# A change to a kernel

A Trainium2 kernel in raw Bass. Each change is traced through the code before it is run; then its result is given, and at the end why.

## The inputs

From the reference program:

~~~python
D_MODEL = 1024
BATCH = 1
SEQ = 512
DEPTH = 2
MEM_LEN = 256
Q_BLOCK = 128
MAX_GROUPS = 8
N_BRANCHES = 4
BRANCH_WIDTH = 256
MLA_HEADS = 4
MLA_NOPE = 64
MLA_ROPE = 32
MLA_V = 64
MLA_Q_RANK = 384
MLA_KV_RANK = 256
ROPE_THETA = 10000.0
SB_HEADS = 4
SB_HEAD_DIM = 64
FOX_HEADS = 4
FOX_HEAD_DIM = 64
MEM_HEADS = 4
MEM_HEAD_DIM = 64
MERGE_RANK = 128
RMS_EPS = 1e-6
LN_EPS = 1e-5
DEEPNORM_ALPHA = (2 * DEPTH) ** 0.25
DEEPNORM_BETA = (8 * DEPTH) ** -0.25
IN_SPLITS = (
    MLA_Q_RANK,
    MLA_KV_RANK,
    MLA_ROPE,
    3 * SB_HEADS * SB_HEAD_DIM,
    3 * FOX_HEADS * FOX_HEAD_DIM,
    FOX_HEADS,
    MEM_HEADS * MEM_HEAD_DIM,
    N_BRANCHES * BRANCH_WIDTH,
    MERGE_RANK,
)
IN_WIDTH = sum(IN_SPLITS)
HEAD_DIM = 64
GRID_W = 64
NQ_A = 4
NKV_A = 2
NQ_B = 4
NKV_B = 2
NH_C = 4
NQ_D = 4
NKV_D = 2
DIFF_DIM = HEAD_DIM // 2
BRANCH_W = 4 * HEAD_DIM
D_MIX = 4 * BRANCH_W
WINDOW = 128
NA_KH = 8
NA_KW = 16
EPS = 1e-6
NEG_INF = -1e30
_drawn_inputs = setup_inputs
def setup_inputs(seed=0):
    out = dict(first_inputs(seed))
    for name, value in second_inputs(seed + 1).items():
        if name != "x":
            out[name + "_2"] = value
    return out
def setup_inputs(seed=0):
    import zlib
    import numpy as np
    out = dict(_drawn_inputs(seed))
    spreads = {}
    factors = {'mem': 5.462,
     'mla_q_norm': 8.0,
     'mla_w_qb': 4.766,
     'mla_kv_norm': 8.0,
     'mla_w_kvb': 3.329,
     'fox_forget_bias': 3.524,
     'w_mem_kv': 5.187,
     'norm_g_2': 4.154,
     'qn_a_2': 8.0,
     'kn_a_2': 8.0,
     'sink_b_2': 8.0,
     'rpb_c_2': 8.0,
     'lam_q2_2': 4.734,
     'lam_k2_2': 8.0,
     'subln_d_2': 8.0,
     'final_g_2': 2.779}
    for name, (base, spread) in spreads.items():
        noise = np.random.default_rng([zlib.crc32(name.encode()), seed]).standard_normal(out[name].shape)
        drawn = base * np.exp(spread * noise) if base else spread * noise
        out[name] = __import__('jax').numpy.asarray(drawn.astype(out[name].dtype))
    for name, factor in factors.items():
        out[name] = (out[name] * factor).astype(out[name].dtype)
    return out
~~~

## The kernel

This version passes the check below. Parts that the changes do not touch are left out, as marked.

~~~python
import functools
import itertools
from contextlib import ExitStack
import numpy as np
import concourse.bass as bass
import concourse.mybir as mybir
F32 = mybir.dt.float32
F32R = mybir.dt.float32r
I32 = mybir.dt.int32
ALU = mybir.AluOpType
ACT = mybir.ActivationFunctionType
AXX = mybir.AxisListType.X
# ... lines 13 to 26 left out
def constants():
    parts = []
    at = 0
    def put(name, a):
        nonlocal at
        a = np.asarray(a, np.float32)
        if a.shape[0] < P:
            a = np.concatenate([a, np.zeros((P - a.shape[0], a.shape[1]), np.float32)])
        CONST_COLS[name] = (at, at + a.shape[1])
        at += a.shape[1]
        parts.append(a)
# ... lines 38 to 44 left out
    put("one", np.ones((P, 1)))
# ... lines 46 to 54 left out
    put("ones", np.ones((P, P)))
# ... lines 56 to 92 left out
    def __init__(self, sem, step=1):
        self.sem, self.step, self.n, self.values = sem, step, 0, {}
    def mark(self, *keys, ends=()):
        self.n += self.step
        for k in keys:
            self.values[k] = self.n
        for use in ends:
            use.ended[self] = self.n
        return self.step
    def at(self, key):
        return self.values.get(key, 0)
class Counted:
    def then_inc(self, sem, n):
        return self
    def wait_ge(self, sem, n):
        return self
# ... lines 109 to 117 left out
    def wait_ge(self, signal, value):
        if self.seen.get(signal, 0) < value:
            self.seen[signal] = value
            self.e.wait_ge(signal.sem, value)
class Use:
    def __init__(self, slot, before):
        self.slot, self.before, self.ended = slot, before, {}
    def free(self):
        return self.before.ended.items() if self.before else ()
# ... lines 127 to 139 left out
def give(*uses):
    for u in uses:
        u.slot.busy, u.slot.since = False, next(GIVEN)
# ... lines 143 to 148 left out
BEFORE = {"sb": "mem", "fox": "mla", "D": "A", "C": "B"}
# ... lines 150 to 167 left out
def cost_of(s):
# ... lines 169 to 184 left out
    if k in ("dqk", "squares", "rope1", "rope2", "qsquares", "dsquares"):
        return 860
    return 0
def weights_in_order():
# ... lines 189 to 201 left out
    for l in range(2):
        for br, o in (("A", 0), ("B", 768), ("D", 2560), ("C", 1536)):
            names = ["q", "k", "v", "g"] if br == "C" else ["q", "kv", "g"]
# ... lines 205 to 215 left out
def plan(known):
    steps, measured, table = [], {}, [None]
    def put(kind, **at):
        sets = FUNCTIONS.get(kind)
        if sets and table[0] not in sets:
            table[0] = sets[0]
            steps.append(Step("set", name=sets[0]))
        if kind == "table" and at["n"] == 12:
            table[0] = LOGS
        steps.append(Step(kind, **at))
        return steps[-1]
# ... lines 227 to 229 left out
    TM, TA = Ring([Slot(i) for i in range(3)]), Ring([Slot(i) for i in range(3, 6)])
# ... lines 231 to 270 left out
    def wdone(j):
        last = next(s for s in reversed(steps) if s.kind == "mm" and s["j"] == j)
        last.a["done"] = True
    def pieces(ks, end, stop, **at):
        for k in range(len(ks)):
            over = k + 1 >= len(ks)
            put("mm", ks=ks[k:k + 1], k0=ks[0], row=FIRST_ROW.get(WEIGHTS[at["j"]][0], 0), first=at["start"] and k == 0, last=end and over, stop=stop and over,
# ... lines 278 to 285 left out
        yield from pieces(ks, end, stop, start=start, mode=mode, j=j, c0=c0, c1=c1, act=act, n=n, tile=tile, b=b, off=off)
# ... lines 287 to 336 left out
    def run(g):
        last = None
        for x in g:
            if x is not None:
                last = x
        return last
# ... lines 343 to 412 left out
        before, late, spaced = None, None, 0
# ... lines 414 to 441 left out
    def attention_in_pairs(l, br, front, finish):
        us, finish = finish
        sm, rt, tt, ob = {}, {}, {}, {}
        halfway = br in ("C", "fox")
# ... lines 446 to 500 left out
    def stick_pair(l, br, c, ii, sm, rt):
# ... lines 502 to 509 left out
        def items(first):
            ready = now() + 5000
            second = sticks(1)
            yield first, ready
# ... lines 514 to 554 left out
            if now() >= ready or f > LEAD:
                ready = step(tail)
            else:
                fills()
        while f < LEAD:
            fills()
        f0, m, ready, span = f, 0, 0, max(total_f - LEAD - SPARE.get(tag[0], 8000), 1)
        while True:
            if ready is not None and now() >= ready and (f - f0) * total_m >= m * span:
                t = now()
                ready = step(main)
                m += now() - t
            elif not fills():
                break
        def counted():
            n, r = m, ready
            while r is not None:
                yield r
                t = now()
                r = step(main)
                n += now() - t
            measured[tag] = n, f
        return counted()
    def finish_main(tail):
        rest_of(tail)
        GR[0] = ALL
    def chain(*gens):
        for g in gens:
            yield from g
    def advance_all(gens):
        for g in reversed(gens):
            next(g, None)
        tick()
    def finish(chains):
        gens = [chain(*c) for c in chains]
        while gens:
            for g in list(gens):
                if next(g, g) is g:
                    gens.remove(g)
            tick()
    def proj_fm(name, l, br, part, ep, wide):
        w = wnext(name)
        for c in range(2):
            b = yield from gemm("fm", w, 128 * c, 128 * c + 128, ("x", ep), range(8))
            put("head", l=l, br=br, part=part, c=c, b=b, wide=wide)
            give(b)
            yield
        wdone(w)
    def proj_tok(name, l, br, ep):
        w = wnext(name)
        for i in range(4):
            b = yield from gemm("tok", w, 0, 256, ("x", ep), range(8), tile=i)
            put("value", l=l, br=br, i=i, b=b)
            give(b)
            yield
        wdone(w)
    def mem_features(l):
        for i in range(2):
            run(features(f"mem{l}", i, X0))
        give(*X0)
    def mem_parts(l):
        for n in range(2):
            w = wnext(f"mkv{n}")
            for c in range(2):
                if n == 0:
                    b = drain(gemm("fm", w, 128 * c, 128 * c + 128, ("mem", l), range(8), n=256))
                else:
                    b = drain(gemm("tok", w, 0, 256, ("mem", l), range(8), tile=c))
                put("mkv", l=l, n=n, c=c, b=b)
                give(b)
                if c:
                    wdone(w)
                yield
    def mla_proj(l, box):
        sq = []
        def take_tile(w, c0):
            b = yield from gemm("fm", w, c0, c0 + 128, ("x", l), range(8))
            tm = TM.take()
            put("raw", l=l, n=len(sq), b=b, tm=tm)
            give(b)
# ... lines 635 to 644 stand in the diff
            tn = TN.take()
            put("normed", l=l, b=b, tm=tm, tn=tn, dim=dim, grp=grp, gain=gain)
            give(b, tm, tn)
            ready = now() + 5000
            for _ in range(40):
                if now() < ready:
                    yield
            put("normhi", l=l, grp=grp)
        w = wnext("cq0")
        yield from take_tile(w, 0)
        yield from take_tile(w, 128)
        wdone(w)
        w = wnext("cq1")
        yield from take_tile(w, 0)
        b = yield from gemm("fm", w, 128, 256, ("x", l), range(8))
        wdone(w)
        put("rawcopy", l=l, n=3, b=b)
        give(b)
        norm_q = normed((0, 1, 2), 384, "qn")
        next(norm_q)
        sq.append(TM.take())
        put("rawsquare", l=l, n=3, tm=sq[3])
        yield
        w = wnext("ckr")
        yield from take_tile(w, 0)
        next(norm_q, None)
        b = yield from gemm("fm", w, 128, 256, ("x", l), range(8))
        put("krope", l=l, b=b)
        give(b)
        rest_of(norm_q)
        wdone(w)
        norm_kv = normed((3, 4), 256, "kvn")
        next(norm_kv)
        yield
        g0 = gate("g0", l, "mla", l)
        for x in g0:
            if x is not None:
                box["u"] = x
            next(norm_kv, None)
            yield
        rest_of(norm_kv)
        w = wnext("qb")
        for c in range(2):
            b = yield from gemm("fm", w, 128 * c, 128 * c + 128, ("nq", l), range(3))
            put("qnope", l=l, c=c, b=b)
            give(b)
            tick()
            yield
        def turn_rope(part, src):
            b, t2 = GR[0].take(), TM.take()
            put("rope1", l=l, part=part, src=src, b=b, tm=t2)
            give(b, t2)
        b = yield from gemm("fm", w, 256, 384, ("nq", l), range(3))
        tm = TM.take()
        put("qb", l=l, b=b, tm=tm)
        give(b)
        wdone(w)
        turn_rope("k", None)
        yield
        w = wnext("kvb")
        for c in range(2):
            b = yield from gemm("fm", w, 128 * c, 128 * c + 128, ("nkv", l), range(2))
            put("knope", l=l, c=c, b=b)
            give(b)
            tick()
            yield
        turn_rope("q", tm)
        give(tm)
        for i in range(4):
            b = yield from gemm("kvv", w, 256, 512, ("nkv", l), range(2), tile=i)
            put("mlav", l=l, i=i, b=b)
            give(b)
            tick()
            yield
        wdone(w)
        e_ = TM.take()
        put("foxgate", l=l, e=e_)
        give(e_)
    def gate_into(box, name, br, l):
        for x in gate(name, l, br, l):
# ... lines 725 to 741 left out
    def merge_term(l, m, n, w, k0, c0, first):
        b = yield from gemm("up", w, c0, c0 + 128, ("mr", l), (k0 + 2,))
        tm = TM.take()
# ... lines 745 to 748 left out
        put("mterm", l=l, m=m, n=n, b=b, tm=tm, first=first)
# ... lines 750 to 785 left out
    for l in range(2):
# ... lines 787 to 874 left out
        if l:
# ... lines 876 to 884 left out
            first = first_pieces(2, late)
# ... lines 886 to 921 left out
    def project(l, br, box, opening=((None, None), ((), ()))):
# ... lines 923 to 940 left out
        if br == "C":
# ... lines 942 to 963 left out
        tm = TM.take()
# ... lines 965 to 981 left out
    def put_pair(n, b, l, br, sides):
        tm = TM.take()
        sq = TA.take() if br == "A" else None
        put("pair", l=l, br=br, n=n, b=b, tm=tm, sq=sq)
        give(b)
        sides.append(behind(n, l, br, tm, sq))
    def behind(n, l, br, tm, sq):
# ... lines 989 to 993 left out
        if br == "A":
            b = GR[0].take()
            put("qsquares", l=l, n=n, b=b, sq=sq)
            yield
            tn = TN.take()
            put("qnormed", l=l, n=n, b=b, sq=sq, tn=tn, src=tm)
            give(b, tn, sq)
# ... lines 1001 to 1043 left out
    for l in range(2):
        box, tail = {}, iter(())
        run(project(l, "A", box, first))
        first = {}
# ... lines 1048 to 1065 left out
        def part(i, m, k, b=None):
            fresh = b is None
            return drain(gemm("tok2", first["w"], 512 * m, 512 * m + 512, ("yc", l, k), (k,), tile=i, b=b, start=fresh))
        for n, br in enumerate("ABDC"):
            u, turned = box["u"], box.get("vturn")
            box = {}
            fill = project(l, "ABDC"[n + 1], box) if br != "C" else out_partial(l, tail, box)
# ... lines 1073 to 1079 left out
            else:
                att = attention_in_pairs(l, br, softmax_pair, out_gated(u, {"A": 0, "B": 2, "C": 6}[br]))
# ... lines 1082 to 1089 left out
        first["w"] = wnext("wo2b")
# ... lines 1091 to 1122 left out
        wdone(first["w"])
        if l == 0:
            first = first_pieces(3, late)
# ... lines 1126 to 1140 left out
def build(nc, ctx, a, out):
# ... lines 1142 to 1165 left out
    def C(name, p0=0, p1=P):
        lo, hi = CONST_COLS[name]
        return cst[p0:p1, lo:hi]
# ... lines 1169 to 1171 left out
    def bank(use):
        return banks[use.slot.i][:, :]
    def tm(use):
        return tmp[:, use.slot.i, :]
# ... lines 1176 to 1183 left out
    n_head = CONST_COLS["ones"][0]
# ... lines 1185 to 1211 left out
    QKV = {"mem": (narrow(setB, 3072)[0], mk, mv), "mla": (*narrow(setA, 4096)[0:2], wide_a[2]), "sb": narrow(setB, 3072),
           "fox": wide_a, "A": paired(setA), "B": paired(setB), "C": narrow(setB, 2048), "D": paired(setA)}
# ... lines 1214 to 1233 left out
    w_hi, a_hi, a_copy, a_att, a_turn, a_fn = (signal(n) for n in ("w_hi", "a_hi", "a_copy", "a_att", "a_turn", "a_fn"))
    w_lo, a_lo, v_copy, v_att, v_turn, v_fn = (signal(n) for n in ("w_lo", "a_lo", "v_copy", "v_att", "v_turn", "v_fn"))
# ... lines 1236 to 1252 left out
    def pieces_of(j):
# ... lines 1254 to 1261 left out
        if j >= FIRST2:
            src = a["w_in_2"][l]
            if name[0] == "C" or name.endswith("kv"):
# ... lines 1265 to 1278 left out
        at = {"ckr": [(0, 512, 128), (128, 2208, 32), (160, 2208, 32), (192, 640, 32), (224, 640, 32)],
              "qb": [(64 * h, 96 * h, 64) for h in range(4)] + [(256 + 32 * h, 96 * h + 64, 32) for h in range(4)],
              "kvb": [(64 * h + 256 * r, 128 * h + 64 * r, 64) for r in range(2) for h in range(4)]}
# ... lines 1282 to 1289 left out
    def tensor_program(e):
# ... lines 1291 to 1296 left out
        def act_ready(act, k, upto):
# ... lines 1298 to 1316 left out
            elif what == "yc":
                w.wait_ge(y_lo, y_lo.at(("out", act[1], "C", act[2])))
# ... lines 1319 to 1334 left out
        for s in STEPS:
# ... lines 1336 to 1338 left out
            elif k == "feat":
# ... lines 1340 to 1355 left out
                for q in range(4):
                    c = 128 * (4 * half + q)
                    t = e.transpose(bank(b)[:, 128 * q:128 * q + 128], src[:, c:c + 128], C("ident"))
                t.then_inc(feat.sem, feat.mark(b, ("feat", ep, i, half), ends=s["src"]))
            elif k == "mm":
                j, b, mode, n, tile = s["j"], s["b"], s["mode"], s["n"], s["tile"]
                c0, c1, act = s["c0"], s["c1"], s["act"]
                if s["first"]:
# ... lines 1364 to 1369 left out
                for q in s["ks"]:
# ... lines 1371 to 1393 left out
                    start = s["first"] and q == s["ks"][0]
# ... lines 1395 to 1398 left out
                if s["last"] or s["done"]:
                    t.then_inc(gemm.sem, gemm.mark(*([b] if s["last"] else []), *([("w", j)] if s["done"] else [])))
# ... lines 1401 to 1415 left out
                        t.then_inc(logit.sem, logit.mark(b))
            elif k == "qk":
                l, br, c, i = s["l"], s["br"], s["c"], s["i"]
                lo, hi = keys_of(br, i)
                heads_ready(l, br)
                for b in s["b"]:
                    for g, v in b.free():
                        w.wait_ge(g, v)
                q_, k_, _ = QKV[br]
                ti, tk = slice(128 * i, 128 * i + 128), slice(128 * lo, 128 * hi)
                for half, b in enumerate(s["b"]):
                    r = slice(64 * half, 64 * half + 64)
                    if br in ("A", "B"):
                        lhs, rhs = q_[r, c, ti], k_[r, tk]
                    elif br == "fox":
                        lhs, rhs = q_[:, 2 * c + half, ti], k_[:, 2 * c + half, tk]
                    else:
                        lhs, rhs = q_[r, c, ti], k_[r, c, tk]
                    t = e.matmul(bank(b)[:, 0:128 * (hi - lo)], lhs, rhs, start=True, stop=br != "mla")
                    if br != "mla":
                        t.then_inc(logit.sem, logit.mark(b))
                if br == "mla":
                    for half, b in enumerate(s["b"]):
                        r = slice(64 + 32 * half, 96 + 32 * half)
                        t = e.matmul(bank(b)[:, 0:128 * (hi - lo)], q_rope[r, c, ti], k_rope[r, tk], start=False, stop=True,
                                     tile_position=(64 + 32 * half, 0))
                        t.then_inc(logit.sem, logit.mark(b))
            elif k == "dqk":
                l, c, i = s["l"], s["c"], s["i"]
                heads_ready(l, "D")
                for b in s["b"]:
                    for g, v in b.free():
                        w.wait_ge(g, v)
                q_, k_, _ = QKV["D"]
                for r, b in enumerate(s["b"]):
                    rr = slice(32 * r, 32 * r + 32)
                    t = e.matmul(bank(b), q_[rr, c, 128 * i:128 * i + 128], k_[rr, :], start=True, stop=True,
                                 tile_position=(32 * r, 0))
                    t.then_inc(logit.sem, logit.mark(b))
            elif k == "turn":
                br, i, b, p = s["br"], s["i"], s["b"], s["e"]
                lo, hi = keys_of(br, i)
                for g, v in b.free():
                    w.wait_ge(g, v)
                if br == "D":
                    w.wait_ge(v_att, v_att.at(("mixed", p)))
                elif br == "sb":
                    w.wait_ge(v_att, v_att.at(("sticks", p)))
                else:
                    w.wait_ge(a_att, a_att.at(("exp", p)))
                for j in range(hi - lo):
                    c = slice(128 * j, 128 * j + 128)
                    t = e.transpose(bank(b)[:, c], probs(p)[:, c], C("ident"))
                t.then_inc(turned.sem, turned.mark(b, ends=(p,)))
            elif k == "rturn":
                b = s["b"]
                for g, v in b.free():
                    w.wait_ge(g, v)
                w.wait_ge(v_att, v_att.at(("recip", s["rt"])))
                for i in range(4):
                    c = slice(128 * i, 128 * i + 128)
                    t = e.transpose(bank(b)[:, c], tm(s["rt"])[:, c], C("ident"))
                t.then_inc(aux.sem, aux.mark(b, ends=(s["rt"],)))
            elif k == "pv":
                l, br, c, ih, b = s["l"], s["br"], s["c"], s["ih"], s["b"]
                v_ = QKV[br][2]
                if br in PAIRED:
                    w.wait_ge(v_copy, v_copy.at(("vturn", l, br)))
                for g, v in b.free():
                    w.wait_ge(g, v)
                w.wait_ge(v_turn, v_turn.at((s["t"][0], 1)))
                w.wait_ge(a_turn, a_turn.at((s["t"][1], 1)))
                spans = output_spans(br, ih)
                for n, (j, lo, hi) in enumerate(spans):
                    for half in range(2):
                        vc = 64 * (half if br in PAIRED else 2 * c + half)
                        t = e.matmul(bank(b)[64 * half:64 * half + 64, lo:hi], v_[:, j, vc:vc + 64],
                                     turns(s["t"][half])[:, j, lo - 256 * ih:hi - 256 * ih], start=ih == 0 and n == 0,
                                     stop=n == len(spans) - 1, skip_group_check=True)
                t.then_inc(heado.sem, heado.mark(b, *([("heado", l, br, c)] if ih else []), ends=s["t"]))
# ... lines 1496 to 1506 stand in the diff
                w.wait_ge(d_tail, d_tail.at("tail"))
                for g, v in b.free():
                    w.wait_ge(g, v)
                if s["part"] == "k":
                    w.wait_ge(v_copy, v_copy.at(("krope", s["l"])))
                    src = kp
                else:
                    w.wait_ge(v_copy, v_copy.at(("qb", s["src"])))
                    src = tm(s["src"])
                t = e.matmul(bank(b), C("rot16"), src, start=True, stop=True)
                t.then_inc(aux.sem, aux.mark(b))
            elif k == "rope2":
                b = s["b"]
                for g, v in b.free():
                    w.wait_ge(g, v)
                w.wait_ge(a_copy, a_copy.at(("pair", s["src"])))
                t = e.matmul(bank(b), C(ROT[s["br"]][0]), tm(s["src"]), start=True, stop=True)
                t.then_inc(aux.sem, aux.mark(b))
            elif k in ("qsquares", "dsquares"):
                b = s["b"]
                for g, v in b.free():
                    w.wait_ge(g, v)
                sq = s["sq"] if k == "qsquares" else s["ta"]
                w.wait_ge(a_fn, a_fn.at(("square", sq)))
                t = e.matmul(bank(b), C("bones"), tm(sq), start=True, stop=True)
                t.then_inc(aux.sem, aux.mark(b))
            elif k == "vturn":
                b = s["b"]
                for g, v in b.free():
                    w.wait_ge(g, v)
                w.wait_ge(a_copy, a_copy.at(("vcopy", s["tm"])))
                for i in range(4):
                    c = slice(128 * i, 128 * i + 128)
                    t = e.transpose(bank(b)[:, c], tm(s["tm"])[:, c], C("ident"))
                t.then_inc(feat.sem, feat.mark(b, ends=(s["tm"],)))
    def scalar_program(e):
        w = Waits(e)
        def act(o, i, f, scale=1.0, bias=None, **kw):
            return e.activation(o, i, f, bias=C("zero", 0, i.shape[0]) if bias is None else bias, scale=scale, **kw)
        for s in STEPS:
            k = s.kind
            if k == "begin":
                for i in range(2):
                    t = e.dma_start(xres[:, i, :], a["x"][0][128 * i:128 * i + 128, :])
                    t.then_inc(d_x[i].sem, d_x[i].mark("x"))
                e.preload_act_table_set(LOGS)
                w.wait_ge(d_cst, d_cst.at("head"))
            elif k == "set":
                e.preload_act_table_set(s["name"])
            elif k == "cast":
                j, c = s["j"], s["c"]
                c0, c1 = 512 * c, min(512 * c + 512, WEIGHTS[j][1] * WEIGHTS[j][2])
                if j:
                    w.wait_ge(d_w[j % 2], d_w[j % 2].at(j))
                else:
                    w.wait_ge(d_first[c // 2], d_first[c // 2].at("w"))
                w.wait_ge(gemm, gemm.at(("w", j - 2)))
                e.copy(wh[:, j % 2, c0:c1], wr[:, j % 2, c0:c1]).then_inc(w_hi.sem, w_hi.mark((j, c)))
            elif k == "feat":
                ep, i, half, b = s["ep"], s["i"], s["half"], s["b"]
                w.wait_ge(feat, feat.at(b))
                if ep in (1, 2):
                    w.wait_ge(gemm, gemm.at(LAST_READ["m", ep - 1, i]))
                elif ep == 3:
                    w.wait_ge(gemm, gemm.at(LAST_READ["x", 2]))
                elif ep == "mem1":
                    w.wait_ge(gemm, gemm.at(LAST_READ["y", 0]))
                dst = (yh if ep in MEMS else xh)[:, 4 * half:4 * half + 4, 128 * i:128 * i + 128]
                t = e.copy(dst, bank(b).rearrange("p (k c) -> p k c", k=4))
                t.then_inc(a_hi.sem, a_hi.mark(b))
            elif k == "table" and s["n"] == 12:
                w.wait_ge(v_fn, v_fn.at(("table", 12)))
                act(sin1, ang, ACT.Sin).then_inc(a_fn.sem, a_fn.mark())
                act(red, ang, ACT.Sin, scale=0.5).then_inc(a_fn.sem, a_fn.mark("sines"))
                e.preload_act_table_set("natural_log_exp_and_others")
            elif k == "lambdas":
                w.wait_ge(v_fn, v_fn.at("lamred"))
                act(ls[:, 0:4], ls[:, 0:4], ACT.Exp).then_inc(a_fn.sem, a_fn.mark("lambdas"))
            elif k == "head" and s["part"] == "q":
                l, br, c, b = s["l"], s["br"], s["c"], s["b"]
# ... lines 1587 to 1639 left out
            elif k in ("raw", "rawsquare"):
# ... lines 1641 to 1647 left out
                act(tm(s["tm"]), raw(s["n"]), ACT.Square).then_inc(a_fn.sem, a_fn.mark(("square", s["tm"])))
            elif k == "rroot":
# ... lines 1650 to 1652 left out
                act(tm(s["tm"]), bank(s["b"]), ACT.Ln, 1.0 / s["dim"], C("eps6")).then_inc(a_fn.sem, a_fn.mark())
                w.wait_ge(a_fn, a_fn.n)
                act(tm(s["tm"]), tm(s["tm"]), ACT.Exp, -0.5).then_inc(a_fn.sem, a_fn.mark(("root", s["tm"])))
            elif k == "normhi":
                for n in s["grp"]:
# ... lines 1658 to 1669 left out
            elif k == "foxgate":
# ... lines 1671 to 1678 left out
                act(e_, e_, ACT.Ln, bias=C("one", 0, 36)).then_inc(a_fn.sem, a_fn.mark(("foxgate", s["l"])))
# ... lines 1680 to 1724 left out
            elif k == "norm_x" and s["n"] == 0:
                l, i, st = s["l"], s["i"], stats[:, s["i"], :]
                w.wait_ge(v_fn, v_fn.at(("aggr", l, i)))
                act(st[:, 26:27], st[:, 25:26], ACT.Ln, 1.0, C("eps5")).then_inc(a_fn.sem, a_fn.mark())
                w.wait_ge(a_fn, a_fn.n)
                act(st[:, 26:27], st[:, 26:27], ACT.Exp, -0.5).then_inc(a_fn.sem, a_fn.mark(("lnroot", l, i)))
            elif k == "rms1":
# ... lines 1732 to 1743 left out
                act(st[:, 32:33], st[:, 30:31], ACT.Ln, 1.0 / D, C("eps6")).then_inc(a_fn.sem, a_fn.mark())
# ... lines 1745 to 1809 left out
            elif k == "pair":
# ... lines 1811 to 1822 left out
                for g, v in s["sq"].free():
                    w.wait_ge(g, v)
                t = act(tm(s["sq"]), bank(s["b"]), ACT.Square)
                t.then_inc(a_fn.sem, a_fn.mark(("square", s["sq"]), ends=(s["b"],)))
            elif k == "qnormed":
                w.wait_ge(aux, aux.at(s["b"]))
                x = tm(s["sq"])
                act(x, bank(s["b"]), ACT.Ln, 1.0 / 64, C("eps6")).then_inc(a_fn.sem, a_fn.mark())
                w.wait_ge(a_fn, a_fn.n)
                act(x, x, ACT.Exp, -0.5).then_inc(a_fn.sem, a_fn.mark(("root", s["sq"])))
# ... lines 1833 to 1850 left out
            elif k == "dgate":
# ... lines 1852 to 1854 left out
                act(tm(s["ta"]), tmpz[:, :], ACT.Square).then_inc(a_fn.sem, a_fn.mark(("square", s["ta"])))
            elif k == "dsquares":
                w.wait_ge(aux, aux.at(s["b"]))
                x = tm(s["ta"])
                act(x, bank(s["b"]), ACT.Ln, 1.0 / 64, C("eps6")).then_inc(a_fn.sem, a_fn.mark())
# ... lines 1860 to 1866 left out
    def vector_program(e):
        w = Waits(e)
        def newton_wide(o, b, dim, tn, *key):
# ... lines 1870 to 1872 left out
            t = e.scalar_tensor_tensor(x, bank(b), dim * 1e-6, o, ALU.add, ALU.mult)
# ... lines 1874 to 1877 left out
            e.scalar_tensor_tensor(o, x, 1.5, o, ALU.add, ALU.mult).then_inc(v_fn.sem, v_fn.mark(*key, ends=(tn,)))
            w.wait_ge(v_fn, v_fn.n)
        def newton(rs, var, scale, eps, x, y, root):
            e.tensor_scalar(y, var, -0.5 * scale, -0.5 * eps, ALU.mult, ALU.add).then_inc(v_fn.sem, v_fn.mark())
# ... lines 1882 to 1885 left out
            e.scalar_tensor_tensor(rs, x, 1.5, rs, ALU.add, ALU.mult).then_inc(v_fn.sem, v_fn.mark())
# ... lines 1887 to 1894 left out
        for s in STEPS:
# ... lines 1896 to 1901 left out
                c0, c1 = 512 * c, min(512 * c + 512, WEIGHTS[j][1] * WEIGHTS[j][2])
                w.wait_ge(w_hi, w_hi.at((j, c)))
                t = e.tensor_tensor(wl[:, j % 2, c0:c1], wr[:, j % 2, c0:c1], wh[:, j % 2, c0:c1].bitcast(F32), ALU.subtract)
                t.then_inc(w_lo.sem, w_lo.mark((j, c)))
            elif k == "feat":
                ep, i, half, b = s["ep"], s["i"], s["half"], s["b"]
                w.wait_ge(a_hi, a_hi.at(b))
                at = (slice(None), slice(4 * half, 4 * half + 4), slice(128 * i, 128 * i + 128))
                h_, l_ = (yh, yl) if ep in MEMS else (xh, xl)
                t = e.tensor_tensor(l_[at], bank(b).rearrange("p (k c) -> p k c", k=4), h_[at].bitcast(F32), ALU.subtract)
                t.then_inc(a_lo.sem, a_lo.mark(("feat", ep, i, half), ends=(b,)))
            elif k == "table":
                n = s["n"]
                magic = float(1.5 * 2 ** 23)
                if n == 0:
                    w.wait_ge(d_pos, d_pos.at("pos"))
                    e.tensor_copy(pos, pos_i).then_inc(v_fn.sem, v_fn.mark())
                    w.wait_ge(v_fn, v_fn.n)
                    e.tensor_scalar(ang, pos, C("invf"), None, ALU.mult).then_inc(v_fn.sem, v_fn.mark())
                w.wait_ge(v_fn, v_fn.n)
                if n < 12:
                    period = TWO_PI * (1 << 22, 1 << 11, 1)[n // 4]
                    if n % 4 == 0:
                        t = e.tensor_scalar(kk, ang, float(np.float32(1 / period)), magic, ALU.mult, ALU.add)
                        t.then_inc(v_fn.sem, v_fn.mark())
                        w.wait_ge(v_fn, v_fn.n)
                        e.tensor_scalar(kk, kk, magic, None, ALU.subtract).then_inc(v_fn.sem, v_fn.mark())
                    else:
                        c = parts_of(period)[n % 4 - 1]
                        t = e.scalar_tensor_tensor(ang, kk, -c, ang, ALU.mult, ALU.add)
                        t.then_inc(v_fn.sem, v_fn.mark())
                else:
                    t = e.tensor_scalar(ang, ang, 3.1415925, -3.1415925, ALU.min, ALU.max)
                    t.then_inc(v_fn.sem, v_fn.mark(("table", 12)))
                    w.wait_ge(a_fn, a_fn.at("sines"))
                    e.tensor_tensor(red, red, red, ALU.mult).then_inc(v_fn.sem, v_fn.mark())
                    w.wait_ge(v_fn, v_fn.n)
                    t = e.tensor_scalar(cos1, red, -2.0, 1.0, ALU.mult, ALU.add)
                    t.then_inc(v_fn.sem, v_fn.mark("tables"))
            elif k == "lambdas":
                w.wait_ge(d_tail, d_tail.at("tail"))
                e.tensor_copy(identr[:, :], C("ident")).then_inc(v_fn.sem, v_fn.mark())
                e.tensor_copy(strict[:, :], C("strict")).then_inc(v_fn.sem, v_fn.mark("masks"))
                w.wait_ge(d_par, d_par.at("par"))
                w.wait_ge(d_lam, d_lam.at("lam"))
                for l in range(2):
                    for f in range(2):
                        x = lamt[:, l, 2 * f, :]
                        e.tensor_tensor(x, x, lamt[:, l, 2 * f + 1, :], ALU.mult).then_inc(v_fn.sem, v_fn.mark())
                        w.wait_ge(v_fn, v_fn.n)
                        t = e.tensor_reduce(ls[:, 2 * l + f:2 * l + f + 1], x, AXX, ALU.add)
                        t.then_inc(v_fn.sem, v_fn.mark("lamred"))
                w.wait_ge(a_fn, a_fn.at("lambdas"))
                for l in range(2):
                    li = 0.8 - 0.6 * float(np.exp(-0.3 * l))
                    x, one = lam[:, l:l + 1], slice(l, l + 1)
                    e.tensor_tensor(x, ls[:, 2 * l:2 * l + 1], ls[:, 2 * l + 1:2 * l + 2], ALU.subtract).then_inc(
                        v_fn.sem, v_fn.mark())
                    w.wait_ge(v_fn, v_fn.n)
                    e.tensor_scalar(x, x, -1.0, -li, ALU.mult, ALU.add).then_inc(v_fn.sem, v_fn.mark())
                    e.tensor_scalar(sub[:, one], pcol(f"sub{l}"), 0.5 * (1.0 - li), None, ALU.mult).then_inc(v_fn.sem, v_fn.mark())
                    e.tensor_scalar(qna8[:, one], pcol(f"qna{l}"), 0.125, None, ALU.mult).then_inc(v_fn.sem, v_fn.mark())
                    e.tensor_scalar(nsink[:, l, :], pcol(f"sink{l}", n=4), -1.0, None, ALU.mult).then_inc(
                        v_fn.sem, v_fn.mark("lambdas"))
            elif k == "value" and s["i"] % 2 == 0:
                l, br, i, b = s["l"], s["br"], s["i"], s["b"]
                w.wait_ge(gemm, gemm.at(b))
                w.wait_ge(heado, heado.at(("heado", l, BEFORE[br], 1)))
                t = e.tensor_copy(QKV[br][2][:, i, :], bank(b)[:, 0:256])
                t.then_inc(v_copy.sem, v_copy.mark(("value", l, br, i), ends=(b,)))
            elif k == "gate":
                c, b = s["c"], s["b"]
                w.wait_ge(a_fn, a_fn.at(("gate", s["u"], c)))
                x = gated(s["u"])[:, c, :]
                t = e.scalar_tensor_tensor(x, x, 1.0, bank(b), ALU.add, ALU.mult)
                t.then_inc(v_fn.sem, v_fn.mark(("gate", s["u"], c), ends=(b,)))
            elif k == "mkv" and s["n"] == 1:
                l, c, b = s["l"], s["c"], s["b"]
                w.wait_ge(gemm, gemm.at(b))
                if l:
# ... lines 1982 to 1987 stand in the diff
                w.wait_ge(a_fn, a_fn.at(("root", s["tm"])))
                newton_wide(x, s["b"], s["dim"], s["tn"])
                v_fn.values[("sums", s["b"])] = v_fn.n
                for q, n in enumerate(s["grp"]):
                    t = e.scalar_tensor_tensor(raw(n), raw(n), pcol(f"{s['gain']}{l}", q), x, ALU.mult, ALU.mult)
                    t.then_inc(v_fn.sem, v_fn.mark(("normed", l, n), ends=(s["tm"],)))
            elif k == "krope":
                l = s["l"]
                w.wait_ge(gemm, gemm.at(s["b"]))
                w.wait_ge(d_par1, d_par1.at("par"))
                t = e.tensor_scalar(fz[:, :], bank(s["b"])[0:36, :], pcol(f"fb{l}", 0, 0, 36), None, ALU.add)
                t.then_inc(v_fn.sem, v_fn.mark(("foxz", l)))
                e.tensor_copy(kp, bank(s["b"])).then_inc(v_copy.sem, v_copy.mark(("krope", l), ends=(s["b"],)))
            elif k == "qnope":
                w.wait_ge(gemm, gemm.at(s["b"]))
                w.wait_ge(v_fn, v_fn.at("tables"))
                t = e.tensor_copy(QKV["mla"][0][:, s["c"], :], bank(s["b"]))
                t.then_inc(v_copy.sem, v_copy.mark(("qnope", s["l"], s["c"]), ends=(s["b"],)))
            elif k == "qb":
                w.wait_ge(gemm, gemm.at(s["b"]))
                for g, v in s["tm"].free():
                    w.wait_ge(g, v)
                t = e.tensor_copy(tm(s["tm"]), bank(s["b"]))
                t.then_inc(v_copy.sem, v_copy.mark(("qb", s["tm"]), ends=(s["b"],)))
            elif k == "rope1":
                l, part, b, t2 = s["l"], s["part"], s["b"], tm(s["tm"])
                src = kp if part == "k" else tm(s["src"])
                w.wait_ge(aux, aux.at(b))
                for g, v in s["tm"].free():
                    w.wait_ge(g, v)
                w.wait_ge(v_fn, v_fn.at("tables"))
                e.tensor_tensor(t2, bank(b), sin1, ALU.mult).then_inc(v_fn.sem, v_fn.mark(ends=(b,)))
                e.tensor_tensor(src, src, cos1, ALU.mult).then_inc(v_fn.sem, v_fn.mark())
                w.wait_ge(v_fn, v_fn.n)
                if part == "k":
                    t = e.tensor_tensor(k_rope[64:128, :], kp[64:128, :], t2[64:128, :], ALU.add)
                    t.then_inc(v_fn.sem, v_fn.mark(("rope1", l, "k"), ends=(s["tm"],)))
                else:
                    for c in range(2):
                        r = slice(64 * c, 64 * c + 64)
                        t = e.tensor_tensor(q_rope[64:128, c, :], src[r, :], t2[r, :], ALU.add)
                        t.then_inc(v_fn.sem, v_fn.mark(("rope1", l, "q"), ends=(s["tm"], s["src"])))
            elif k == "foxgate":
                l, e_ = s["l"], tm(s["e"])[0:36, :]
                w.wait_ge(a_fn, a_fn.at(("foxgate", l)))
                e.scalar_tensor_tensor(e_, fz[:, :], 0.0, e_, ALU.min, ALU.subtract).then_inc(v_fn.sem, v_fn.mark())
                w.wait_ge(v_fn, v_fn.n)
                t = e.tensor_tensor_scan(fz[:, :], e_, e_, 0.0, ALU.add, ALU.bypass)
                t.then_inc(v_fn.sem, v_fn.mark(("foxsum", l), ends=(s["e"],)))
            elif k == "mergeup":
                w.wait_ge(a_hi, a_hi.at(("mergeup", s["l"])))
                t = e.tensor_tensor(mrl[:, :], bank(s["b"]), mrh[:, :].bitcast(F32), ALU.subtract)
                t.then_inc(a_lo.sem, a_lo.mark(("mergeup", s["l"]), ends=(s["b"],)))
            elif k == "mterm":
                l, m, n, b, x = s["l"], s["m"], s["n"], s["b"], tm(s["tm"])
                w.wait_ge(gemm, gemm.at(b))
                w.wait_ge(a_fn, a_fn.at(("tanh", s["tm"])))
                if s["first"]:
                    w.wait_ge(heado, heado.at(("heado", l, "sb", 1)))
                    t = e.scalar_tensor_tensor(macc[:, m, :], x, 1.0, bank(b), ALU.add, ALU.mult)
                    t.then_inc(v_fn.sem, v_fn.mark(("macc", l, m), ends=(b, s["tm"])))
                else:
                    t = e.scalar_tensor_tensor(x, x, 1.0, bank(b), ALU.add, ALU.mult)
                    t.then_inc(v_fn.sem, v_fn.mark(("mterm", s["tm"]), ends=(b,)))
                    if n == 2 and m % 2:
                        w.wait_ge(p_fn, p_fn.at(("macc1", l, m)))
                        w.wait_ge(v_fn, v_fn.n)
                        t = e.tensor_tensor(macc[:, m, :], macc[:, m, :], x, ALU.add)
                        t.then_inc(v_fn.sem, v_fn.mark(("macc", l, m), ends=(s["tm"],)))
            elif k == "merged":
                l, m = s["l"], s["m"]
                w.wait_ge(a_hi, a_hi.at(("merged", l, m)))
                w.wait_ge(v_fn, v_fn.at(("macc", l, m)))
                t = e.scalar_tensor_tensor(xl[:, m, :], macc[:, m, :], 0.5, xh[:, m, :].bitcast(F32), ALU.mult, ALU.subtract)
                t.then_inc(a_lo.sem, a_lo.mark(("merged", l, m)))
            elif k == "resid":
                l, m, i, b = s["l"], s["m"], s["i"], s["b"]
                w.wait_ge(gemm, gemm.at(b))
                w.wait_ge(d_res, d_res.at(("ln", l)))
                x = xres[:, i, 512 * m:512 * m + 512]
                t = e.scalar_tensor_tensor(x, x, float(ALPHA), bank(b), ALU.mult, ALU.add)
# ... lines 2069 to 2071 left out
            elif k == "norm_x":
# ... lines 2073 to 2082 left out
                else:
                    newton(st[:, 26:27], st[:, 25:26], 1.0, 1e-5, st[:, 27:28], st[:, 28:29], ("lnroot", l, i))
                    t = e.scalar_tensor_tensor(x, x, st[:, 26:27], lnp[:, 1, :], ALU.mult, ALU.add)
# ... lines 2086 to 2094 left out
            elif k == "qk":
# ... lines 2096 to 2100 left out
                for half, (b, p) in enumerate(zip(s["b"], s["e"])):
# ... lines 2102 to 2112 left out
                    elif br == "C":
# ... lines 2114 to 2117 left out
                    e.tensor_tensor_reduce(probs(p)[:, 0:n], ps, m, -SCALE.get(br, 1.0), least, ALU.add, ALU.min, nm).then_inc(
                        v_att.sem, v_att.mark(("max", b), ("masked", l, br, c), ends=(b,)))
            elif k == "recip":
                sums = sm(s["sm"], 8, 8)
                if s["br"] == "B":
                    w.wait_ge(a_att, a_att.at(("sink", s["sm"])))
                    e.tensor_tensor(sums, sums, sm(s["sm"], 24, 8), ALU.add).then_inc(v_att.sem, v_att.mark())
# ... lines 2125 to 2142 left out
            elif k == "dmix":
                l, i = s["l"], s["i"]
                first, ratio = (small[:, s["sm"].slot.i, c + i:c + i + 5:4] for c in (8, 24))
# ... lines 2146 to 2149 left out
                t = e.scalar_tensor_tensor(ratio, ratio, lam[:, l:l + 1], first, ALU.mult, ALU.mult)
                t.then_inc(v_att.sem, v_att.mark())
                w.wait_ge(v_att, v_att.n)
                for half in range(2):
                    d, p, use = probs(s["e"][half]), s["e"][half], s["ta"][half]
                    t = e.scalar_tensor_tensor(d, tm(use), sm(s["sm"], 24 + 4 * half + i), d, ALU.mult, ALU.add)
# ... lines 2156 to 2198 left out
            elif k == "rope2":
# ... lines 2200 to 2217 left out
                t = e.tensor_tensor(dst, src, t2, ALU.add)
# ... lines 2219 to 2222 left out
            elif k == "qnormed":
                l, n, x, src = s["l"], s["n"], tm(s["sq"]), tm(s["src"])
                q_, k_, _ = QKV["A"]
                w.wait_ge(a_fn, a_fn.at(("root", s["sq"])))
                newton_wide(x, s["b"], 64, s["tn"])
                t = e.tensor_tensor(k_ if n == 2 else q_[:, n, :], src, x, ALU.mult)
                t.then_inc(v_fn.sem, v_fn.mark(("paired", l, "A", n), ends=(s["sq"], s["src"])))
# ... lines 2230 to 2236 left out
            elif k == "acc":
# ... lines 2238 to 2241 left out
                t = e.tensor_tensor(x, x, bank(b), ALU.add)
# ... lines 2243 to 2249 left out
            elif k == "dgate":
                l, c, ta = s["l"], s["c"], s["ta"]
                w.wait_ge(a_fn, a_fn.at(("square", ta)))
# ... lines 2253 to 2268 left out
            elif k == "sum":
# ... lines 2270 to 2275 left out
                t = e.tensor_tensor(xres[:, i, c], xacc[:, i, c], bank(b), ALU.add)
                t.then_inc(v_fn.sem, v_fn.mark(("sum", l, i, m), ends=(b,)))
    def gpsimd_program(e):
# ... lines 2279 to 2283 left out
        for s in STEPS:
# ... lines 2285 to 2302 left out
            elif k == "normhi":
                l = s["l"]
                for n in s["grp"]:
# ... lines 2306 to 2316 left out
            elif k == "mterm" and not s["first"] and not (s["n"] == 2 and s["m"] % 2):
# ... lines 2318 to 2322 left out
                t = e.tensor_tensor(macc[:, m, :], macc[:, m, :], tm(x), ALU.add)
                t.then_inc(p_fn.sem, p_fn.mark(("macc", l, m) if n == 2 else ("macc1", l, m), ends=(x,)))
            elif k == "bias":
# ... lines 2326 to 2329 left out
                t = e.tensor_tensor(dst, dst, C("cmask").unsqueeze(1).to_broadcast([P, 14, 64]), ALU.add)
                t.then_inc(p_fn.sem, p_fn.mark(("bias", l, h)))
    def sync_program(e):
# ... lines 2333 to 2337 left out
        for s in STEPS:
# ... lines 2339 to 2411 left out
            elif k == "bias":
# ... lines 2413 to 2416 left out
                if l:
                    w.wait_ge(v_att, v_att.at(("masked", 0, "C", 1)))
# ... lines 2419 to 2467 left out
~~~

## The check

Each version is built for the chip and then run in the instruction-level simulator with its race detector on. The run must end, and the outputs must be finite and agree with the reference within bounds. A version can fail by a data race, a semaphore race, a deadlock, NaN or inf, wrong values, a read of memory that it has not written, or a refusal by the build. The simulator fills memory that was never written with NaN and refuses most reads of bytes that still belong to an earlier tile.

## Change 1, to the kernel above

~~~diff
--- before.py
+++ after.py
@@ -635,10 +635,13 @@
             sq.append(tm)
             yield
         def normed(grp, dim, gain):
+            for n in grp[1:]:
+                put("sqsum", tm=sq[grp[0]], add=sq[n])
+                give(sq[n])
+            yield
             b = GR[0].take()
-            for n in grp:
-                put("squares", l=l, n=n, b=b, tm=sq[n], first=n == grp[0], last=n == grp[-1])
-                give(sq[n])
+            put("squares", l=l, b=b, tm=sq[grp[0]])
+            give(sq[grp[0]])
             tm = TM.take()
             put("rroot", l=l, b=b, tm=tm, dim=dim)
             yield
@@ -1496,11 +1499,10 @@
             elif k == "squares":
                 b = s["b"]
                 w.wait_ge(d_tail, d_tail.at("tail"))
-                if s["first"]:
-                    for g, v in b.free():
-                        w.wait_ge(g, v)
-                w.wait_ge(a_fn, a_fn.at(("square", s["tm"])))
-                t = e.matmul(bank(b), C("ones"), tm(s["tm"]), start=s["first"], stop=s["last"])
+                for g, v in b.free():
+                    w.wait_ge(g, v)
+                w.wait_ge(v_fn, v_fn.at(("sqsum", s["tm"])))
+                t = e.matmul(bank(b), C("ones"), tm(s["tm"]), start=True, stop=True)
                 t.then_inc(aux.sem, aux.mark(b, ends=(s["tm"],)))
             elif k == "rope1":
                 b = s["b"]
@@ -1982,6 +1984,13 @@
                     w.wait_ge(heado, heado.at(("heado", 0, "mem", 1)))
                 t = e.tensor_copy(mv[:, c, :], bank(b)[:, 0:256])
                 t.then_inc(v_copy.sem, v_copy.mark(("mkv", l, 1, c), ends=(b,)))
+            elif k == "sqsum":
+                x = tm(s["tm"])
+                w.wait_ge(a_fn, a_fn.at(("square", s["tm"])))
+                w.wait_ge(a_fn, a_fn.at(("square", s["add"])))
+                w.wait_ge(v_fn, v_fn.at(("sqsum", s["tm"])))
+                t = e.tensor_tensor(x, x, tm(s["add"]), ALU.add)
+                t.then_inc(v_fn.sem, v_fn.mark(("sqsum", s["tm"]), ends=(s["add"],)))
             elif k == "normed":
                 l, x = s["l"], tm(s["tm"])
                 w.wait_ge(d_par1, d_par1.at("par"))
~~~

### Trace

1. The hunks in the diff's order:
 - Planner `normed`: puts one `sqsum` step per member of `grp[1:]`, gives `sq[n]` back, yields, then takes one bank, puts one `squares` on `sq[grp[0]]`, gives that slot and takes `tm` for `rroot`. It touches the `TM` ring (3 slots), `GR[0]` banks and the step order.
 - Tensor `squares`: one matmul with `start=True, stop=True` replaces the group. The wait on `a_fn` `("square", tm)` becomes one on `v_fn` `("sqsum", tm)`. The mark on `aux` stays.
 - Vector `sqsum`: new branch with two `a_fn` waits, one wait on `v_fn` `("sqsum", tm)`, then an in-place add of two `[128, 512]` SBUF slots, marking `v_fn` under that same key and ending `s["add"]`.

2. Slots of `TM`, by hand. Before `norm_q`, `sq[0]`, `sq[1]` and `sq[2]` hold all 3.
 - First `next(norm_q)`: two `sqsum` steps give back `sq[1]` and `sq[2]`; 1 slot is held.
 - `sq.append(TM.take())` takes the second for `sq[3]`, and `take_tile` of `ckr` takes the third for `sq[4]`.
 - Second `next(norm_q, None)`: `squares` is put, `sq[0]` is given, and `TM.take()` gets a slot for `rroot`; 3 are held.
 - `rest_of(norm_q)` gives `tm` back. For `(3, 4)`: `sqsum` gives `sq[4]`, then `squares` gives `sq[3]`, and `tm` is taken.
 The ring never needs a fourth slot in this generator, so the planner finds space. Other users of `TM` between yields are partly left out; the held count here is at most the earlier peak of 3.

3. Banks. The bank for `squares` used to be taken before the first yield and is now taken after it. Its hold is shorter at the front. In the kv case it is taken inside the loop over `g0`, where the earlier version already held it beside the gate's bank. Nothing printed raises the count.

4. Is the reused memory protected? `sq[3]` takes a slot given by `sq[1]` or `sq[2]`. Those uses now end through `ends=(s["add"],)` on `v_fn`, which `free()` exposes as `before.ended.items()`. The scalar write of `rawsquare` sits behind lines 1641 to 1647, left out; the printed `pair` branch shows the form of that wait. For `sq[0]`, the end is the `aux` mark of `squares`, which follows the add through its `v_fn` wait. This closes as far as the printed lines go.

5. Arithmetic and operands. Ones times (s0 + s1 + s2) equals the sum of three ones-products, in fp32, apart from rounding. The add has both inputs in SBUF over 128 partitions and writes SBUF, which is legal on VectorE. Both inputs start at partition 0, so the quadrant rule of the Trainium skill's VectorE page is not touched. `start=True` clears the `has_written` bits of the bank and one matmul fills it. The values would be right if the add ran.

6. Waits of the tensor side. `squares` lost the direct wait on the square, but the add waits for both squares, so the ordering is transitive: `a_fn`, then the add, then `v_fn`. With two adds, the key must give the later value. `mark` does `self.values[k] = self.n`, so the last mark wins, and the tensor wait would cover both adds.

7. That raises a question about when `values` is filled. Engine programs refer to one another in a circle: `squares` originally waited on `a_fn`, marked by the scalar program, while scalar `qnormed` waits on `aux.at(s["b"])`, marked by the tensor program. Whichever is emitted first needs values that the other has not yet marked, and `at` returns 0 for a missing key, which would drop the wait. The class `Counted`, whose `then_inc` and `wait_ge` do nothing, is the stand-in that lets all programs run once to count. The call sites are in left-out lines, but the circle of printed waits works only if `values` survives from a counting run into the emitting run.

8. Now the vector branch in the emitting run, for the first `sqsum` of `(0, 1, 2)`. Let `v_fn.n` be N when the branch is reached.
 - In the counting run the first add marked N+1.
 - The second add is a later vector step on the same key, at N+2 if nothing lies between them; the planner puts them with no yield between, so nothing does.
 - `values[("sqsum", sq[0])]` therefore holds N+2 when emission begins.
 - `w.wait_ge(v_fn, v_fn.at(("sqsum", s["tm"])))` becomes a wait for at least N+2.
 - `seen[v_fn]` cannot be that high from own-engine waits on `v_fn.n`, which are at most N, so the wait is emitted.

9. Can anyone else supply the count? `v_fn` is marked in the vector program in the printed lines, and the N+1 and N+2 increments are those of the two adds themselves. Both stand behind the wait on the same in-order queue. The engine stops at count N, waiting for N+2.

10. The second trip reads the key after the first emission rewrote it to N+1, so that wait alone would be proper. The group `(3, 4)` has one `sqsum`: its key holds M+1, its own increment, and it waits for M+1 with the count at M. That one is stuck too. Both layers repeat the pattern.

11. Do passing branches use an own-engine key this way? Vector `qnope` waits on `v_fn.at("tables")` and `merged` on `("macc", l, m)`, keys marked by earlier steps and never by the waiting instruction. Same-engine chains otherwise use `w.wait_ge(v_fn, v_fn.n)`, the running count. The new line is the printed one that names a key its own instruction marks.

12. Weighing. Slots, banks, operands and sums hold up. The fault met first is the vector engine's wait on an increment that it has yet to issue, certain on every schedule once the counting run fills `values`. TensorE then waits at `squares`, and the rest stalls behind it. The remaining doubt is the left-out set-up: if values were somehow cleared for the vector program alone, the first wait would be 0 and the version would probably pass. The forecast is a deadlock.

Verdict before the run: it deadlocks (chance of passing: 7 in 100).

### Result

The version deadlocked.

~~~text
DeadlockException: Deadlock detected!
simulate(): machine quiescent with 50 timeline(s) still parked — deadlock:
  core 0 I-107: parked on SemWait { wait: SyncWait { sync_type: semaphore, id: 112, ant_name: Some("w_lo"), wait_mode: sem_ge_imm, wait_value: Some(16), wait_reg: None }, receive_overhead_ns: 0 }
  core 0 I-12192: parked on SemWait { wait: SyncWait { sync_type: semaphore, id: 117, ant_name: Some("v_fn"), wait_mode: sem_ge_imm, wait_value: Some(26), wait_reg: None }, receive_overhead_ns: 8 }
  core 0 I-1271: parked on SemWait { wait: SyncWait { sync_type: semaphore, id: 117, ant_name: Some("v_fn"), wait_mode: sem_ge_imm, wait_value: Some(27), wait_reg: None }, receive_overhead_ns: 29 }
[cut]
~~~

## Trying a fix

Steps 8 and 9 found this fault: the 27 on `v_fn` is likely N+2, the count for which the first add and `squares` both wait, and 26 is likely the wait of a user of the slot that add frees. The message is cut and names no engine. A repair that orders the adds by a wait must name earlier increments only.

~~~diff
--- before.py
+++ after.py
@@ -1989,5 +1989,5 @@
                 w.wait_ge(a_fn, a_fn.at(("square", s["tm"])))
                 w.wait_ge(a_fn, a_fn.at(("square", s["add"])))
-                w.wait_ge(v_fn, v_fn.at(("sqsum", s["tm"])))
+                w.wait_ge(v_fn, v_fn.n)
                 t = e.tensor_tensor(x, x, tm(s["add"]), ALU.add)
                 t.then_inc(v_fn.sem, v_fn.mark(("sqsum", s["tm"]), ends=(s["add"],)))
~~~

The running count `v_fn.n` holds only increments already issued, so the first add waits for at most N and the second for the first add's N+1. The tensor wait keeps the last mark and covers both adds. No step, slot or bank changes. The remaining risk is a race hidden by the deadlock at a reused `TM` slot, whose wait in the `raw` branch is left out; that wait is likely present. Chance of passing: 91 in 100.

The patched version passed the check.

The pass confirms that the two adds and `squares` now run in order in the simulator; the patched version was not run on a chip. The patch alters only the wait of the add, so its pass points to that wait; the park at 27 alone does not, since `squares` waits for the same count. The patch cures the fault and keeps the change whole. The first add also waits for earlier `v_fn` increments it may not read, as other vector branches do. The wait before `rawsquare` stays a guess at left-out lines, though the pass fits it.

## Why change 1 failed

The deciding rule comes from the code: an instruction may not wait for its own increment, nor for a later one of its own in-order engine. Before the change, `squares` waited on `a_fn`, marked by the scalar program, so no engine waited on itself there. A chip would hang too (not run); the Trainium skill's page on debugging hangs lists unsatisfiable semaphore waits as a cause.

The trace in hindsight. The forecast was right. Step 8 decided it, with step 9 ruling out any other supplier of the count; both hold. Steps 7 and 8 rested on the left-out set-up for a counting run that leaves `values` filled; the deadlock, gone once that one wait was changed, bears that out and answers the doubt kept in step 12, where cleared values would have given a first wait of 0. Step 4 leaned on left-out lines for the `rawsquare` wait. Step 3 looked at the front of the bank's hold only: in `norm_q` the hold now also reaches past the `krope` gemm, since `normed` is put one resumption later. The pass of the patched version fits steps 2 to 6: slots, banks, operands and values held up in the simulator. The stall of `(3, 4)` in step 10 lies behind the first one, so the failing run did not test it.

To carry over. When an added instruction waits on a key of its own engine's signal in a builder that looks counts up by key, check whether that same instruction, or a later one, marks the key; a wait within one engine may name only a count that earlier instructions supply, such as a key last marked before it or the running count before its own mark.
